# A change to a kernel

A Trainium2 kernel in Tile for eight cores. Each change is traced through the code before it is run; then its result is given, and at the end why.

## The inputs

From the reference program:

~~~python
D_MODEL = 1024
BATCH = 1
SEQ = 1024
DEPTH = 2
DEC_BATCH = 1
DEC_SEQ = 512
PAST_LEN = 128
N_META = 16
HEAD_DIM = 64
BLOCK = 128
WINDOW = 128
ROPE_THETA = 10000.0
EPS = 1e-6
NEG_INF = -1e30
A_WIDTH = D_MODEL // 2
A_HEADS = A_WIDTH // HEAD_DIM
A_KV_HEADS = A_HEADS // 4
A_GROUP = A_HEADS // A_KV_HEADS
B_WIDTH = D_MODEL - A_WIDTH
B_VDIM = 2 * HEAD_DIM
B_HEADS = B_WIDTH // B_VDIM
MIX_WIDTH = A_WIDTH + B_WIDTH
A_Q = A_HEADS * HEAD_DIM
A_KV = A_KV_HEADS * HEAD_DIM
B_QK = 2 * B_HEADS * HEAD_DIM
IN_SIZES = (A_Q, A_KV, A_KV, A_WIDTH, B_QK, B_QK, B_WIDTH, B_WIDTH)
IN_WIDTH = A_Q + 2 * A_KV + A_WIDTH + 2 * B_QK + 2 * B_WIDTH
kernel_name = 'hymba_style_window_gqa_diff_attn_encoder'
_drawn_inputs = setup_float32
def setup_float32(seed: int = 0) -> dict:
    key = jax.random.key(0)
    ks = jax.random.split(key, 14)
    f32 = jnp.float32
    return {
        'x_prompt': jax.random.normal(ks[0], (BATCH, SEQ, D_MODEL), f32),
        'x_sample': jax.random.normal(ks[1], (DEC_BATCH, DEC_SEQ, D_MODEL), f32),
        'meta_tokens': jax.random.normal(ks[2], (N_META, D_MODEL), f32),
        'w_in': jax.random.normal(ks[3], (DEPTH, D_MODEL, IN_WIDTH), f32) * D_MODEL ** -0.5,
        'w_out': jax.random.normal(ks[4], (DEPTH, MIX_WIDTH, D_MODEL), f32) * MIX_WIDTH ** -0.5,
        'pre_norm_g': 1.0 + 0.02 * jax.random.normal(ks[5], (DEPTH, D_MODEL), f32),
        'post_norm_g': 1.0 + 0.02 * jax.random.normal(ks[6], (DEPTH, D_MODEL), f32),
        'sink_logits': 0.5 * jax.random.normal(ks[7], (DEPTH, A_HEADS), f32),
        'lambda_q1': 0.1 * jax.random.normal(ks[8], (DEPTH, HEAD_DIM), f32),
        'lambda_k1': 0.1 * jax.random.normal(ks[9], (DEPTH, HEAD_DIM), f32),
        'lambda_q2': 0.1 * jax.random.normal(ks[10], (DEPTH, HEAD_DIM), f32),
        'lambda_k2': 0.1 * jax.random.normal(ks[11], (DEPTH, HEAD_DIM), f32),
        'subln_g': 1.0 + 0.02 * jax.random.normal(ks[12], (DEPTH, B_VDIM), f32),
    }
def setup_float32(seed=0):
    import zlib
    import numpy as np
    out = dict(_drawn_inputs(seed))
    spreads = {}
    factors = {}
    for name, (base, spread) in spreads.items():
        noise = np.random.default_rng([zlib.crc32(name.encode()), seed]).standard_normal(out[name].shape)
        drawn = base * np.exp(spread * noise) if base else spread * noise
        out[name] = __import__('jax').numpy.asarray(drawn.astype(out[name].dtype))
    for name, factor in factors.items():
        out[name] = (out[name] * factor).astype(out[name].dtype)
    return out
def setup_inputs():
    return {k: jnp.asarray(v).astype(jnp.bfloat16) for k, v in setup_float32(0).items()}
~~~

## The kernel

This version passes the check below. Parts that the changes do not touch are left out, as marked.

~~~python
# ... lines 1 to 4 stand in the diff
from concourse import mybir
F32 = mybir.dt.float32
BF = mybir.dt.bfloat16
ALU = mybir.AluOpType
ACTF = mybir.ActivationFunctionType
AX = mybir.AxisListType
NC8 = ("core_a", "core_b", "hbm")
GROUPS = [list(range(8))]
EPS = 1e-6
T = 196
LOADSETS = "natural_log_exp_and_others"
def input_shard_spec():
    return {
        "x_prompt": (None, NC8, None),
        "x_sample": (None, NC8, None),
        "meta_tokens": (NC8, None),
# ... lines 21 to 49 left out
def kernel(tc, ins, outs):
    nc = tc.nc
    V, A, P, G = nc.vector, nc.scalar, nc.tensor, nc.gpsimd
    tab_d = nc.inline_tensor(_tables(), name="ropetab")
    cst_d = nc.inline_tensor(_consts(), name="constmat")
    FS = {"P": 128, "S": 68}
    T0 = {"P": 0, "S": 128}
    SC = 0.125
    def after(d, trig):
        tc.add_manual_dep(
            d.ins, trig.ins.name,
            mybir.DependencyInfo(mybir.DependencyClass.Sync, mybir.DependencyReason.DATA),
            reason="dma order")
    with tc.sbuf_pool(name="const", bufs=1) as cp, \
            tc.sbuf_pool(name="wts", bufs=1) as wp, \
            tc.sbuf_pool(name="act", bufs=1) as ap, \
            tc.sbuf_pool(name="dbl", bufs=2) as dp, \
            tc.psum_pool(name="ps", bufs=1) as pp:
        def big(name):
            return pp.tile([128, 2, 512], F32, name=name, tag="big", bufs=2)
        def acc(name, dt=F32):
            return pp.tile([128, 512 if dt == F32 else 1024], dt, name=name, tag="acc", bufs=3)
        def misc(name, dt=F32):
# ... lines 73 to 91 stand in the diff
            w_in, w_out = ins["w_in"], ins["w_out"]
            w_specs = {"kv": (512, 256), "bk": (1792, 512), "bv": (2304, 512), "aq": (0, 512), "bq": (1280, 512),
                       "ag": (768, 512), "bg": (2816, 512)}
            W = {}
            def load_w(l, nm):
                off, n = w_specs[nm]
                if nm in ("aq", "ag"):
                    W[nm[1], l] = wp.tile([128, 8, 1024], BF, name=f"w_{nm}{l}", tag=f"w_{nm}")
                if nm[1] in "qg":
# ... lines 101 to 106 left out
                return [nc.sync.dma_start(out=t[:, :, :], in_=src[:, :, off:off + n])]
# ... lines 108 to 114 left out
            nc.gpsimd.dma_start(out=vrow2[0:16, :], in_=ins["post_norm_g"].rearrange("l (c p) -> (l c) p", p=128))
            nc.gpsimd.dma_start(out=vrow2[16:18, :], in_=ins["subln_g"][:, :])
            sinkt = cp.tile([128, 2], BF, name="sinkt")
            nc.gpsimd.dma_start(out=sinkt[:], in_=ins["sink_logits"].rearrange("l o -> (l o)").partition_broadcast(128))
            lamv = cp.tile([128, 4, 128], BF, name="lamv")
            for i, nm in enumerate(("lambda_q1", "lambda_k1", "lambda_q2", "lambda_k2")):
                nc.gpsimd.dma_start(out=lamv[:, i, :], in_=ins[nm].rearrange("l d -> (l d)").partition_broadcast(128))
            pgb = cp.tile([128, 1024], BF, name="pgb")
            nc.gpsimd.dma_start(out=pgb[:], in_=ins["post_norm_g"][1].partition_broadcast(128))
# ... lines 124 to 130 left out
                pv = misc(f"pvec{r0}", BF)
                n = r1 - r0
                P.transpose(pv[:, 0:n], (vrow2 if r0 else vrow)[:], ident[0:n, 0:n])
                V.tensor_copy(vec[:, r0:r1], pv[:, 0:r1 - r0])
            vectors(0, 16)
            def pre_g(l, c):
                return vec[:, 8 * l + c:8 * l + c + 1]
            def post_g(l, c):
# ... lines 139 to 145 stand in the diff
            G.memset(RL[:], 1.0)
            for s in "SP":
                G.memset(Q["A", s][64:128, :, :], 0.0)
                G.memset(Q["B", s][0:64, :, :], 0.0)
            G.memset(sndv[:, :, 128:129], 1.0)
            G.memset(sndv[:, :, 193:194], 1.0)
            G.memset(VBs[:, 0:4, 128:129], 1.0)
            G.memset(VAs[:, 0:4, 64:65], 1.0)
            G.memset(PQ[:, 288:400], 0.0)
            PAs = {s: ap.tile([128, FS[s] // 16 if s == "P" else 4, 3, 128], BF, name=f"PA{s}") for s in "PS"}
            for s, nb in (("S", 4), ("P", 8)):
                G.memset(PAs[s][:, 0, 0, :], 0.0)
                G.memset(PAs[s][:, nb - 1, 2, :], 0.0)
# ... lines 159 to 161 left out
            def newT(d, nm, s, l, bufs=2):
                d[s] = dp.tile([128, 8, FS[s]], BF, name=f"{nm}{s}{l}", tag=f"{nm}{s}", bufs=bufs)
                return d[s]
            for s, x, n in (("S", xb, 68), ("P", xa, 128)):
                F = FS[s]
                newT(xT, "xT", s, 0), newT(hT, "hT", s, 0), newT(sq, "sq", s, 0, 1)
                pt = acc(f"ptx{s}", BF)
                ptv = pt[:, 0:8 * F].rearrange("p (c t) -> p c t", t=F)
                for c in range(8):
                    P.transpose(ptv[:, c, :], x[0:n, 128 * c:128 * c + 128], ident[0:n, 0:n])
                g_b = vec[:, 0:8].unsqueeze(2).to_broadcast([128, 8, F])
                A.activation(sq[s][:], ptv, ACTF.Square)
                V.tensor_tensor(hT[s][:], ptv, g_b, ALU.mult)
                V.tensor_copy(xT[s][:], ptv)
# ... lines 176 to 179 left out
            sublns = cp.tile([128, 2], F32, name="sublns")
# ... lines 181 to 183 left out
            def small_vectors():
                vectors(16, 34)
                for l in range(2):
                    V.tensor_scalar(sublns[:, l:l + 1], vec[:, 32 + l:33 + l], 1.0 - lam_init[l], None, ALU.mult)
                lprod = cp.tile([128, 2, 2, 64], F32, name="lprod")
                V.tensor_tensor(lprod[:].rearrange("p a l d -> p a (l d)"), lamv[:, 0::2, :], lamv[:, 1::2, :], ALU.mult)
# ... lines 190 to 196 left out
            for l in range(2):
                if l == 0:
                    rstd, cs, rtk, ys = {}, {}, {}, {}
                def prenorm(s, l=l):
                    F = FS[s]
# ... lines 202 to 208 left out
                    r = dp.tile([128, n], F32, name=f"rstd{s}{l}", tag=f"rstd{s}", bufs=1)
# ... lines 210 to 212 left out
                    c2 = dp.tile([128, 2, F], BF, name=f"cs{s}{l}", tag=f"cs{s}", bufs=1)
                    V.tensor_tensor(c2[:], tab[:, :, T0[s]:T0[s] + F], rstd[s].unsqueeze(1).to_broadcast([128, 2, F]), ALU.mult)
                    cs[s] = c2
                def proj(out, w, n, s):
                    F = FS[s]
# ... lines 218 to 222 left out
                def rope(src, n, outf, s, name):
                    F = FS[s]
                    raw = dp.tile([128, 4, F], BF, name=name + "raw", tag="raw" + s)
                    A.activation(raw[:, 0:n, :], src, ACTF.Copy)
                    def fin():
                        t1 = dp.tile([128, 4, F], BF, name=name + "t1", tag="t1" + s)
                        t2 = dp.tile([128, 4, F], BF, name=name + "t2", tag="t2" + s)
                        pr = acc(f"{name}rot")
                        prv = pr[:, 0:n * F].rearrange("p (b t) -> p b t", t=F)
                        P.matmul(prv, rot, raw[:, 0:n, :], start=True, stop=True)
                        V.tensor_tensor(t1[:, 0:n, :], raw[:, 0:n, :], cs[s][:, 0, :].unsqueeze(1).to_broadcast([128, n, F]), ALU.mult)
# ... lines 234 to 256 stand in the diff
                        nsem[0] += 1
                        inc = cc.remote_dma_broadcast_einops(dst, src, remote_sem=sem, rearrange=pat)
                        cc.wait_inc(sem, inc, acquire=[dst])
                        return cc.last_trigger
                    done = {}
                    def stage_kv(s):
                        t = proj(big(f"pkv{s}{l}")[:, 0, :], W["kv", l], 2 if s == "S" else 1, s)
                        F = FS[s]
                        def out_ak(t1, t2):
                            akc = dp.tile([128, F], BF, name=f"akc{s}{l}", tag=f"akc{s}", bufs=1)
                            V.tensor_tensor(akc[:], t1[:, 0, :], t2[:, 0, :], ALU.add)
                            V.tensor_copy(sndk[s][0:64, 0:4, :], akc[0:64, :].unsqueeze(1).to_broadcast([64, 4, F]))
                            V.tensor_copy(sndk[s][0:64, 4:8, :], akc[64:128, :].unsqueeze(1).to_broadcast([64, 4, F]))
                            if s == "S":
                                avc = dp.tile([128, F], BF, name=f"avc{l}", tag="avc", bufs=1)
                                V.tensor_tensor(avc[:], t[:, 1, :], rstd[s], ALU.mult)
                                V.tensor_copy(sav[:, 0:4, :], avc[0:64, :].unsqueeze(1).to_broadcast([64, 4, F]))
                                V.tensor_copy(sav[:, 4:8, :], avc[64:128, :].unsqueeze(1).to_broadcast([64, 4, F]))
                                a2a(rav[:], sav[:])
                        return rope(t[:, 0:1, :], 1, out_ak, s, f"ak{s}{l}")
                    def stage_bk(s):
                        t = proj(big(f"pbk{s}{l}")[:, 0, :], W["bk", l], 4, s)
                        def out_bk(t1, t2):
                            V.tensor_tensor(sndk[s][64:128, 0::2, :], t1[0:64], t2[0:64], ALU.add)
                            done["k", s] = V.tensor_tensor(sndk[s][64:128, 1::2, :], t1[64:128], t2[64:128], ALU.add)
                            a2a(K[s][:], sndk[s][:])
                        return rope(t, 4, out_bk, s, f"bk{s}{l}")
                    def stage_q(s, h):
                        nm = "aq" if h == 0 else "bq"
                        t = proj(big(f"pq{h}{s}{l}")[:, 0, :], W[nm, l], 4, s)
                        def out_q(t1, t2):
                            for e in range(2):
                                r = slice(64 * e, 64 * e + 64)
                                done["q" + str(h), s] = V.tensor_tensor(sndq[s][64 * h:64 * h + 64, e::2, :], t1[r], t2[r], ALU.add)
                            r = slice(64 * h, 64 * h + 64)
                            a2a(Q["AB"[h], s][r], sndq[s][r])
                        return rope(t, 4, out_q, s, f"q{h}{s}{l}")
                    def stage_v(s):
                        t = big(f"pv{s}{l}")
                        F = FS[s]
# ... lines 297 to 303 left out
                        def fin():
                            if s == "S":
                                V.tensor_tensor(sbv[:, 0::2, :], tv, rstd[s].unsqueeze(1).to_broadcast([128, 4, F]), ALU.mult)
                                done["v", s] = V.tensor_copy(sbv[:, 1::2, :], sbv[:, 0::2, :])
                                a2a(rbv[:], sbv[:])
                                return
                            sv = sndv[:].rearrange("p (a b) f -> p a b f", b=4)
                            avt = t[:, 1, 0:128].rearrange("p (a d) -> p a d", d=64).unsqueeze(2).to_broadcast([128, 2, 4, 64])
                            A.activation(sv[:, :, :, 129:193], avt, ACTF.Copy, scale=rtk[s])
                            bvt = t[:, 0, :].rearrange("p (a d) -> p a d", d=128)
                            V.tensor_scalar(sndv[:, 0::2, 0:128], bvt, rtk[s], None, ALU.mult)
                            done["v", s] = V.tensor_copy(sndv[:, 1::2, 0:128], sndv[:, 0::2, 0:128])
                            a2a(rvP[:], sndv[:])
                        return fin
                    gate = {}
                    def stage_gate(s, h):
                        F = FS[s]
                        if h == 0:
                            gate[s] = dp.tile([128, 8, F], BF, name=f"gate{s}{l}", tag=f"gate{s}", bufs=1)
                        t = proj(big(f"pg{h}{s}{l}")[:, 0, :], W["ag" if h == 0 else "bg", l], 4, s)
                        F = FS[s]
                        def fin():
                            z = dp.tile([128, 4, F], BF, name=f"z{s}{l}{h}", tag="z" + s)
                            e = dp.tile([128, 4, F], F32, name=f"e{s}{l}{h}", tag="e" + s, bufs=1)
                            V.tensor_tensor(z[:], t, rstd[s].unsqueeze(1).to_broadcast([128, 4, F]), ALU.mult)
                            V.tensor_scalar(e[:], z[:], -40.0, None, ALU.max)
                            A.activation(e[:], e[:], ACTF.Exp, scale=-1.0)
                            A.activation(e[:], e[:], ACTF.Ln, bias=epst[:, 1:2])
                            sg = dp.tile([128, 4, F], BF, name=f"sg{s}{l}{h}", tag="sg" + s)
                            A.activation(sg[:], e[:], ACTF.Exp, scale=-1.0)
                            def fin2():
                                V.tensor_tensor(gate[s][:, 4 * h:4 * h + 4, :], sg[:], z[:], ALU.mult)
                            return fin2
                        return fin
                    Kx = ap.tile([128, 640], BF, name=f"Kx{l}", tag="Kx")
                    rvx = ap.tile([128, 640], BF, name=f"rvx{l}", tag="rvx")
                    rax = ap.tile([64, 640], BF, name=f"rax{l}", tag="rax")
                    def unpack(dst, src, n):
                        V.tensor_copy(dst[:, 0:512].rearrange("p (r t) -> p r t", t=64), src[0:n, :, 0:64])
                        V.tensor_copy(dst[:, 512:640].rearrange("p (r t) -> p r t", t=16), src[0:n, :, 52:68])
                    def operands_S():
                        unpack(rax, rav, 64)
                        unpack(rvx, rbv, 128)
                        for j0, n in ((0, 4), (4, 1)):
                            pt = acc(f"pvt{l}{j0}", BF)
                            ptv = pt[:].rearrange("p (c t) -> p c t", t=256)
                            for i in range(n):
                                c = slice(128 * (j0 + i), 128 * (j0 + i) + 128)
                                P.transpose(ptv[:, i, 0:128], rvx[:, c], ident)
                                P.transpose(ptv[:, i, 128:192], rax[:, c], ident[0:64, 0:64])
                            if j0 == 0:
                                A.activation(VBs[:, 0:4, 0:128], ptv[:, :, 0:128], ACTF.Copy)
                                V.tensor_copy(VAs[:, 0:4, 0:64], ptv[:, :, 128:192])
                            else:
                                for i in range(2):
                                    V.tensor_scalar(VBs[:, 4 + i, 0:128], ptv[:, 0, 0:128], vm[:, i:i + 1], None, ALU.mult)
                                    V.tensor_scalar(VAs[:, 4 + i, 0:64], ptv[:, 0, 128:192], vm[:, i:i + 1], None, ALU.mult)
                    NB = {"P": 8, "S": 4}
                    def ksrc(s, j):
                        if j == NB[s]:
                            return Kx[:, 512:640]
                        return K["P"][:, j, :] if s == "P" else Kx[:, 128 * j:128 * j + 128]
                    def vsrc(h, s, j):
# ... lines 367 to 371 left out
                        return rvP[:, j, 129:194] if h == "A" else rvP[:, j, 0:129]
                    def qsrc(h, s, b0, b1):
                        q = Q[h, s]
# ... lines 375 to 377 left out
                    def put(s, half, dst0, dst1, src, rl, n):
# ... lines 379 to 381 left out
                        if s == "P":
                            m = V.tensor_tensor(t[:, dst0:dst1, :], src, rlb, ALU.mult)
                        else:
                            V.tensor_tensor(t[:, 2 * dst0:2 * dst1:2, :], src[0:64], rlb[0:64], ALU.mult)
                            m = V.tensor_tensor(t[:, 2 * dst0 + 1:2 * dst1:2, :], src[64:128], rlb[64:128], ALU.mult)
                        done["o" + half, s] = m
                    def send_o(s, half):
                        dst = (ra if half == "A" else rb)[s]
                        return a2a(dst[0:128 if s == "P" else 64], so[half, s][:])
                    def steps_A(s):
                        nb = NB[s]
                        ro = 0 if s == "P" else 8
                        so["A", s] = dp.tile([128 if s == "P" else 64, 8, 64], BF, name=f"soA{s}{l}", tag=f"soA{s}", bufs=1)
# ... lines 395 to 406 left out
                        def scores(j0):
# ... lines 408 to 421 left out
                            V.tensor_tensor(pm, pm, masks.unsqueeze(1).to_broadcast([128, 2, 2, 128]), ALU.mult)
# ... lines 423 to 442 left out
                    def steps_B(s):
                        nb = NB[s]
                        ro = 12 if s == "P" else 20
                        so["B", s] = dp.tile([128 if s == "P" else 64, 8, 128], BF, name=f"soB{s}{l}", tag=f"sndq{s}" if s == "P" else "soBS", bufs=1)
                        ntile = (nb + 2) // 3
                        accs, first, pbs = {}, {}, {}
                        def scores(j):
                            t = big(f"sb{l}{s}{j}")
                            for h in range(nb // 4):
                                P.matmul(t[:, h, :], ksrc(s, j), qsrc("B", s, 4 * h, 4 * h + 4), start=True, stop=True)
                            pb = dp.tile([128, 1024], BF, name=f"pb{l}{s}{j}", tag="pb", bufs=3)
                            A.activation(pb[:, 0:nb * 128], t[:, 0:nb // 4, :].rearrange("p a t -> p (a t)"), ACTF.Exp, scale=SC)
                            pbs[j] = pb
                        def outputs(j):
                            for b in range(nb):
# ... lines 458 to 460 left out
                                m = P.matmul(accs[g][:, 129 * i:129 * i + 129], pbs[j][:, 128 * b:128 * b + 128], vsrc("B", s, j),
                                             start=(j == 0 and i == 0), stop=(j == nb), skip_group_check=True)
                                if j == nb and (i == 2 or b == nb - 1):
# ... lines 464 to 467 left out
                                    put(s, "B", 3 * g, 3 * g + n, v[:, :, 0:128], rl, n)
                            if j == nb:
                                send_o(s, "B")
                        return [(lambda j=j: scores(j), lambda j=j: outputs(j)) for j in range(nb + 1)]
                    def pipeline(steps, extra={}):
                        for i in range(len(steps) + 2):
                            if i < len(steps):
                                steps[i][0]()
                            if i in extra:
                                extra[i]()
                            if i >= 2:
                                steps[i - 2][1]()
                    def step_metas():
                        groups = []
                        def scores():
                            ms = misc("ms")
                            col = 0
                            for h, w in (("B", 129), ("A", 65)):
                                for s in "PS":
                                    c0 = 64 + 2 * (s == "S")
                                    qm = Q[h, "S"][:, :, c0:c0 + 2]
                                    tl = []
                                    for j in (range(NB[s] + 1) if h == "B" else (0, NB[s])):
                                        P.matmul(ms[:, col:col + 16], ksrc(s, j), qm, start=True, stop=True)
                                        tl.append((j, col))
                                        col += 16
# ... lines 494 to 500 stand in the diff
                            mo = misc("mo")
                            off = 0
# ... lines 503 to 508 stand in the diff
                                    V.reciprocal(rl, mo[0:16, off + 128:off + 129])
                                    V.tensor_scalar(smb[:, si, :], mo[0:16, off:off + 128], rl, None, ALU.mult)
                                else:
                                    V.tensor_scalar(rl, mo[0:16, off + 64:off + 65], es[0:16, l:l + 1], None, ALU.add)
                                    V.reciprocal(rl, rl)
                                    V.tensor_scalar(sma[:, si, :], mo[0:16, off:off + 64], rl, None, ALU.mult)
                                off += w
                            a2a(ra["S"][64:68], sma[:], "R (S p) a f -> S (a p) R f")
                            a2a(rb["S"][64:68], smb[:], "R (S p) a f -> S (a p) R f")
                        return [(scores, outputs)]
                    og = {}
                    ow = {}
                    def owner_diff(s):
                        n = FS[s] if (l == 0 or s == "P") else 64
                        b = rb[s]
                        dd = dp.tile([128, 4, 128], F32, name=f"dd{l}{s}", tag="dd", bufs=1)
                        V.scalar_tensor_tensor(dd[0:n], b[0:n, 1::2, :], nlam[0:n, l:l + 1], b[0:n, 0::2, :], ALU.mult, ALU.add)
                        dsq = dp.tile([128, 4, 128], F32, name=f"dsq{l}{s}", tag="dsq", bufs=1)
                        A.activation(dsq[0:n], dd[0:n], ACTF.Square)
                        dss = dp.tile([128, 4], F32, name=f"dss{l}{s}", tag="dss")
                        V.tensor_reduce(dss[0:n], dsq[0:n], AX.X, ALU.add)
                        rsqrt(dss[0:n], dss[0:n], 128, n)
                        dn = dp.tile([128, 4, 128], BF, name=f"dn{l}{s}", tag="dn")
                        V.tensor_tensor(dn[0:n], dd[0:n], dss[0:n].unsqueeze(2).to_broadcast([n, 4, 128]), ALU.mult)
                        ow[s] = dn
                    def owner_T(s):
                        n = FS[s] if (l == 0 or s == "P") else 64
                        og[s] = dp.tile([128, 8, FS[s]], BF, name=f"og{s}{l}", tag=f"og{s}", bufs=1)
                        pt = misc(f"pt{s}{l}", BF)
                        ptv = pt[:].rearrange("p (c t) -> p c t", t=128)
                        a2 = ra[s][0:n].rearrange("p r d -> p (r d)")
                        for c in range(4):
# ... lines 541 to 549 stand in the diff
                        pog = dp.tile([128, 8, F], BF, name=f"pog{s}{l}", tag=f"pog{s}", bufs=1)
                        for c0 in range(0, 8, 2):
                            t = acc(f"po{s}{l}{c0}")
                            tv = t[:, 0:2 * F].rearrange("p (b t) -> p b t", t=F)
# ... lines 554 to 559 stand in the diff
                        def fin1(l=l):
                            pso = misc(f"pso{s}{l}")
                            for c in range(8):
                                P.matmul(pso[:, 0:F], ones, sq2[:, c, :], start=(c == 0), stop=(c == 7))
# ... lines 564 to 569 stand in the diff
                            for h in range(2):
                                cs4 = slice(4 * h, 4 * h + 4)
                                V.tensor_tensor(pog[:, cs4, :], pog[:, cs4, :], rs2[:].unsqueeze(1).to_broadcast([128, 4, F]), ALU.mult)
                                V.tensor_tensor(x1[:, cs4, 0:F], pog[:, cs4, :], xo[:, cs4, 0:F], ALU.add)
                                if l == 0:
                                    A.activation(sq[s][:, cs4, :], x1[:, cs4, :], ACTF.Square)
                                    for c in range(4 * h, 4 * h + 4):
                                        V.tensor_scalar(hT[s][:, c, :], x1[:, c, :], pre_g(1, c), None, ALU.mult)
                        return fin1
                    x1s = {}
                    def to_tokens(dst, s):
                        n = 128 if s == "P" else 64
                        pt = acc("x1t" + s, BF)
# ... lines 583 to 594 stand in the diff
                        yss = dp.tile([128, 1], F32, name=f"yss{s}", tag="yss")
                        tv = t[0:n].rearrange("p a b -> p (a b)")
                        A.activation(jk[0:n], tv, ACTF.Square, accum_out=yss[0:n])
                        rsqrt(yss[0:n], yss[0:n], 1024, n)
                        yn = dp.tile([128, 1024], BF, name=f"yn{s}", tag="yn", bufs=1)
                        V.scalar_tensor_tensor(yn[0:n], tv, yss[0:n], pgb[0:n], ALU.mult, ALU.mult)
                        V.tensor_tensor(ys[s][:], yn[0:n], x1s[s][:], ALU.add)
                    def run(items):
                        pend = []
                        for it in list(items) + [None] * 3:
                            new = [it()] if it else []
                            pend = [f for f in [g() for g in pend] if callable(f)] + new
                    def k_(f, *a):
                        return lambda: f(*a)
                    def with_loads(f, args, key, *loads):
                        def go():
                            g = f(*args)
                            def h():
                                r = g()
                                for nm in loads:
                                    for d in (load_wout(l) if nm == "out" else load_w(l, nm)):
                                        after(d, done[key])
                                return r
                            return h
                        return go
                    def smalls():
                        g = stage_q("S", 1)
                        def h():
                            r = g()
                            small_vectors()
                            return r
                        return h
                    attn = steps_A("S") + steps_B("S")
                    if l == 0:
                        prenorm("S"), prenorm("P")
                        run([k_(stage_kv, "S"), k_(stage_kv, "P"), k_(stage_bk, "S"),
# ... lines 631 to 675 stand in the diff
                inc = cc.remote_dma_broadcast_einops(eb[:], ys["S"][:], remote_sem=cc.sems[1], repeat="R p f -> S p R f")
                cc.wait_inc(cc.sems[1], inc, acquire=[eb[:]])
                inc = cc.remote_dma_broadcast_einops(ea[:], ys["P"][:], remote_sem=cc.sems[0], repeat="R p f -> S p R f")
                cc.wait_inc(cc.sems[0], inc, acquire=[ea[:]])
            nc.scalar.dma_start(out=outs[1][0].rearrange("(r p) d -> p r d", p=64), in_=eb[:])
            nc.sync.dma_start(out=outs[0][0].rearrange("(r p) d -> p r d", p=128), in_=ea[:])
~~~

## The check

Each version is built for the chip and then run in the instruction-level simulator with its race detector on. The run must end, and the outputs must be finite and agree with the reference within bounds. A version can fail by a data race, a semaphore race, a deadlock, NaN or inf, wrong values, a read of memory that it has not written, or a refusal by the build. The simulator fills memory that was never written with NaN and refuses most reads of bytes that still belong to an earlier tile. Tile gives a tile its slot at its first write; tiles of one tag take their slots in the order in which the code first writes them, while other ready work may be reordered; a deadlock over slots is found when the kernel is built.

## Change 1, to the kernel above

~~~diff
--- before.py
+++ after.py
@@ -1,4 +1,5 @@
 import math
+from contextlib import ExitStack
 import numpy as np
 import ml_dtypes
 import concourse.bass as bass
@@ -73,19 +74,41 @@
             return pp.tile([128, 512 if dt == F32 else 1024], dt, name=name, tag="misc", bufs=1)
         A.preload_act_table_set(LOADSETS)
         with tc.manual_schedule():
+            def open_collective(l):
+                sndk, sndq, K, ra, rb = {}, {}, {}, {}, {}
+                for s in "SP":
+                    F = FS[s]
+                    sndk[s] = dp.tile([128, 8, F], BF, name=f"sndk{s}{l}", tag=f"sndk{s}", bufs=1)
+                    sndq[s] = dp.tile([128, 8, F], BF, name=f"sndq{s}{l}", tag=f"sndq{s}", bufs=1)
+                    K[s] = dp.tile([128, 8, F], BF, name=f"K{s}{l}", tag=f"K{s}", bufs=1)
+                    ra[s] = dp.tile([F, 8, 64], BF, name=f"ra{s}{l}", tag=f"ra{s}", bufs=1)
+                    rb[s] = dp.tile([F, 8, 128], BF, name=f"rb{s}{l}", tag=f"rb{s}", bufs=1)
+                F = FS["S"]
+                sbv = dp.tile([128, 8, F], BF, name=f"sbv{l}", tag="sbv", bufs=1)
+                sav = dp.tile([64, 8, F], BF, name=f"sav{l}", tag="sav", bufs=1)
+                rbv = dp.tile([128, 8, F], BF, name=f"rbv{l}", tag="rbv", bufs=1)
+                rav = dp.tile([64, 8, F], BF, name=f"rav{l}", tag="rav", bufs=1)
+                rvP = dp.tile([128, 8, 194], BF, name=f"rvP{l}", tag="rvP", bufs=1)
+                shared = [K["S"][:], K["P"][:], rbv[:], rav[:], rvP[:], ra["S"][:], ra["P"][:], rb["S"][:], rb["P"][:]]
+                shared += [Q[h, s][64 * (h == "B"):64 * (h == "B") + 64] for h in "AB" for s in "PS"]
+                cc = stack.enter_context(tc.collective(replica_groups=GROUPS, shared_outs=shared, sems=15 if l == 0 else 13))
+                return (sndk, sndq, K, ra, rb, sbv, sav, rbv, rav, rvP), cc
+            Q = {(h, s): ap.tile([128, 8, FS[s]], BF, name=f"Q{h}{s}") for h in "AB" for s in "PS"}
+            stack = ExitStack()
+            opened = [open_collective(0)]
             xa = ap.tile([128, 1024], BF, name="xa", tag="xa")
             xb = ap.tile([68, 1024], BF, name="xb", tag="xb")
             cst = cp.tile([128, 642], BF, name="cst")
             vrow = cp.tile([16, 128], BF, name="vrow")
             vrow2 = cp.tile([18, 128], BF, name="vrow2")
+            nc.scalar.dma_start(out=xb[64:66, :], in_=ins["meta_tokens"][:, :])
+            nc.scalar.dma_start(out=xb[66:68, :], in_=ins["meta_tokens"][:, :])
             pid = nc.scalar.partition_id()
             tab = cp.tile([128, 2, T], F32, name="tab")
             nc.scalar.dma_start(out=tab[:], in_=tab_d[bass.ds(pid, 1), :, :, :].rearrange("o p a t -> (o p) a t"))
             nc.sync.dma_start(out=xb[0:64, :], in_=ins["x_sample"][0])
             nc.sync.dma_start(out=cst[:], in_=cst_d[:, :])
             nc.sync.dma_start(out=xa[:], in_=ins["x_prompt"][0])
-            nc.gpsimd.dma_start(out=xb[64:66, :], in_=ins["meta_tokens"][:, :])
-            nc.gpsimd.dma_start(out=xb[66:68, :], in_=ins["meta_tokens"][:, :])
             nc.gpsimd.dma_start(out=vrow[:], in_=ins["pre_norm_g"].rearrange("l (c p) -> (l c) p", p=128))
             masks = cst[:, 384:640].rearrange("p (d t) -> p d t", t=128)
             ident, rot, ones = cst[:, 0:128], cst[:, 128:256], cst[:, 256:384]
@@ -139,7 +162,6 @@
                 return vec[:, 16 + 8 * l + c:16 + 8 * l + c + 1]
             VBs = ap.tile([128, 6, 129], BF, name="VBs")
             VAs = ap.tile([128, 6, 65], BF, name="VAs")
-            Q = {(h, s): ap.tile([128, 8, FS[s]], BF, name=f"Q{h}{s}") for h in "AB" for s in "PS"}
             RL = ap.tile([128, 2, 32], F32, name="RL")
             sndv = ap.tile([128, 8, 194], BF, name="sndvP")
             PQ = ap.tile([128, 400], BF, name="PQ")
@@ -234,23 +256,8 @@
                         V.tensor_tensor(t2[:, 0:n, :], prv, cs[s][:, 1, :].unsqueeze(1).to_broadcast([128, n, F]), ALU.mult)
                         return outf(t1, t2)
                     return fin
-                sndk, sndq, sbv, sav, K, rv, rav, ra, rb = {}, {}, {}, {}, {}, {}, {}, {}, {}
-                for s in "SP":
-                    F = FS[s]
-                    sndk[s] = dp.tile([128, 8, F], BF, name=f"sndk{s}{l}", tag=f"sndk{s}", bufs=1)
-                    sndq[s] = dp.tile([128, 8, F], BF, name=f"sndq{s}{l}", tag=f"sndq{s}", bufs=1)
-                    K[s] = dp.tile([128, 8, F], BF, name=f"K{s}{l}", tag=f"K{s}", bufs=1)
-                    ra[s] = dp.tile([F, 8, 64], BF, name=f"ra{s}{l}", tag=f"ra{s}", bufs=1)
-                    rb[s] = dp.tile([F, 8, 128], BF, name=f"rb{s}{l}", tag=f"rb{s}", bufs=1)
-                F = FS["S"]
-                sbv = dp.tile([128, 8, F], BF, name=f"sbv{l}", tag="sbv", bufs=1)
-                sav = dp.tile([64, 8, F], BF, name=f"sav{l}", tag="sav", bufs=1)
-                rbv = dp.tile([128, 8, F], BF, name=f"rbv{l}", tag="rbv", bufs=1)
-                rav = dp.tile([64, 8, F], BF, name=f"rav{l}", tag="rav", bufs=1)
-                rvP = dp.tile([128, 8, 194], BF, name=f"rvP{l}", tag="rvP", bufs=1)
-                shared = [K["S"][:], K["P"][:], rbv[:], rav[:], rvP[:], ra["S"][:], ra["P"][:], rb["S"][:], rb["P"][:]]
-                shared += [Q[h, s][64 * (h == "B"):64 * (h == "B") + 64] for h in "AB" for s in "PS"]
-                with tc.collective(replica_groups=GROUPS, shared_outs=shared, sems=15 if l == 0 else 13) as cc:
+                (sndk, sndq, K, ra, rb, sbv, sav, rbv, rav, rvP), cc = opened.pop() if opened else open_collective(l)
+                if True:
                     nsem = [0]
                     def a2a(dst, src, pat="R p S f -> S p R f"):
                         sem = cc.sems[nsem[0]]
@@ -494,7 +501,7 @@
                                     groups.append((h, w, s, tl))
                             A.activation(PQ[:, 0:288], ms[:, 0:288], ACTF.Exp, scale=SC)
                             for c0 in (224, 256):
-                                G.affine_select(PQ[:, c0:c0 + 16], PQ[:, c0:c0 + 16], [[1, 16]], ALU.is_ge, 0.0, base=112, channel_multiplier=-1)
+                                V.tensor_tensor(PQ[:, c0:c0 + 16], PQ[:, c0:c0 + 16], masks[:, 0, 112:128], ALU.mult)
                         def outputs():
                             sma = ap.tile([16, 2, 64], BF, name="sma")
                             smb = ap.tile([16, 2, 128], BF, name="smb")
@@ -503,6 +510,9 @@
                             for gi, (h, w, s, tl) in enumerate(groups):
                                 for i, (j, c0) in enumerate(tl):
                                     P.matmul(mo[:, off:off + w], PQ[:, c0:c0 + 128], vsrc(h, s, j), start=(i == 0), stop=(i == len(tl) - 1))
+                                off += w
+                            off = 0
+                            for gi, (h, w, s, tl) in enumerate(groups):
                                 rl = rls[0:16, 24 + gi:25 + gi]
                                 si = int(s == "S")
                                 if h == "B":
@@ -541,9 +551,11 @@
                             P.transpose(ptv[:, c, 0:n], a2[:, 128 * c:128 * c + 128], ident[0:n, 0:n])
                         for c in range(4):
                             P.transpose(ptv[:, 4 + c, 0:n], ow[s][0:n, c, :], ident[0:n, 0:n])
-                        V.tensor_tensor(og[s][:, 0:4, 0:n], ptv[:, 0:4, 0:n], gate[s][:, 0:4, 0:n], ALU.mult)
-                        V.scalar_tensor_tensor(og[s][:, 4:8, 0:n], ptv[:, 4:8, 0:n], sublns[:, l:l + 1], gate[s][:, 4:8, 0:n], ALU.mult, ALU.mult)
-                    def out0(s):
+                        def fin():
+                            V.tensor_tensor(og[s][:, 0:4, 0:n], ptv[:, 0:4, 0:n], gate[s][:, 0:4, 0:n], ALU.mult)
+                            V.scalar_tensor_tensor(og[s][:, 4:8, 0:n], ptv[:, 4:8, 0:n], sublns[:, l:l + 1], gate[s][:, 4:8, 0:n], ALU.mult, ALU.mult)
+                        return fin
+                    def out0(s, hook={}):
                         F = FS[s] if l == 0 else 64
                         wo = W["out", l]
                         sq2 = dp.tile([128, 8, F], BF, name=f"sqo{s}{l}", tag=f"sq{s}", bufs=1)
@@ -554,6 +566,8 @@
                             for c in range(c0, c0 + 2):
                                 for k in range(8):
                                     P.matmul(tv[:, c - c0, :], wo[:, k, 128 * c:128 * c + 128], og[s][:, k, 0:F], start=(k == 0), stop=(k == 7))
+                            if c0 in hook:
+                                hook[c0]()
                             A.activation(sq2[:, c0:c0 + 2, :], tv, ACTF.Square)
                             for c in range(c0, c0 + 2):
                                 A.activation(pog[:, c, :], tv[:, c - c0, :], ACTF.Copy, scale=post_g(l, c))
@@ -564,6 +578,8 @@
                             rs2f = dp.tile([128, F], F32, name=f"rs2f{s}{l}", tag=f"rs2f{s}", bufs=1)
                             rs2 = dp.tile([128, F], BF, name=f"rs2{s}{l}", tag=f"rs2{s}", bufs=1)
                             rsqrt(rs2[:], pso[:, 0:F], 1024, tmp=rs2f[:])
+                            return lambda: fin2(l, rs2)
+                        def fin2(l, rs2):
                             xo, x1 = xT[s], newT(xT, "xT", s, l + 1)
                             if l == 0:
                                 newT(hT, "hT", s, 1), newT(sq, "sq", s, 1, 1)
@@ -583,12 +599,14 @@
                         for c in range(8):
                             P.transpose(pt[0:n, 128 * c:128 * c + 128], xT[s][:, c, 0:n], ident)
                         A.activation(dst[:], pt[0:n, :], ACTF.Copy)
-                    def out1(s):
+                    def out1(s, hook={}):
                         n = 128 if s == "P" else 64
                         wo = W["out", 1]
                         ys[s] = ap.tile([n, 1024], BF, name="y" + s)
                         t = big(f"py{s}")
                         for k in range(8):
+                            if k in hook:
+                                hook[k]()
                             for h in range(2):
                                 P.matmul(t[0:n, h, :], og[s][:, k, 0:n], wo[:, k, 512 * h:512 * h + 512], start=(k == 0), stop=(k == 7))
                         jk = dp.tile([128, 1024], BF, name=f"jk{s}", tag="pb", bufs=3)
@@ -631,45 +649,70 @@
                              with_loads(stage_bk, ("P",), ("k", "P"), "ag"), k_(stage_q, "S", 0),
                              with_loads(stage_q, ("P", 0), ("q0", "P"), "bg"), smalls, k_(stage_q, "P", 1),
                              k_(stage_v, "S"), with_loads(stage_v, ("P",), ("v", "P"), "out"),
-                             k_(stage_gate, "S", 0), k_(stage_gate, "P", 0)])
+                             ])
                         def loads1():
                             for nm in ("kv", "bk", "aq"):
                                 after(load_w(1, nm)[0], done["oB", "S"])
                         unpack(Kx, K["S"], 128)
                         attn += steps_A("P") + step_metas() + steps_B("P")
-                        pipeline(attn, {1: operands_S, 10: loads1, 21: lambda: owner_diff("S")})
+                        pend = []
+                        def gates_a():
+                            pend.append(stage_gate("S", 0))
+                            pend.append(stage_gate("P", 0))
+                            flush()
+                        def flush():
+                            pend[:] = [f for f in [g() for g in pend] if callable(f)]
+                        pipeline(attn, {1: gates_a, 2: operands_S, 3: flush, 4: flush, 10: loads1, 21: lambda: owner_diff("S")})
                         for nm in ("bq", "bv"):
                             after(load_w(1, nm)[0], done["oB", "P"])
-                        run([k_(stage_gate, "S", 1), k_(stage_gate, "P", 1)])
+                        f, h = stage_gate("S", 1), stage_gate("P", 1)
                         for nm in ("ag", "bg"):
                             load_w(1, nm)
-                        owner_T("S")
-                        fS = out0("S")
-                        owner_diff("P")
+                        f = f()
+                        o = owner_T("S")
+                        h = h()
+                        f()
+                        o()
+                        fS = out0("S", {4: lambda: (owner_diff("P"), h())})
+                        oP = owner_T("P")
+                        oP()
+                        fS = fS()
                         fS()
-                        owner_T("P")
                         fP = out0("P")
                     else:
                         prenorm("S")
-                        fP()
-                        run([k_(stage_kv, "S"), k_(stage_bk, "S"), k_(stage_q, "S", 0), k_(stage_q, "S", 1), k_(stage_v, "S")])
+                        run([k_(stage_kv, "S"), k_(stage_bk, "S"), fP, k_(stage_q, "S", 0), k_(stage_q, "S", 1), k_(stage_v, "S")])
                         prenorm("P")
-                        run([k_(stage_kv, "P"), k_(stage_bk, "P"), k_(stage_q, "P", 0), k_(stage_q, "P", 1),
-                             with_loads(stage_v, ("P",), ("v", "P"), "out"), k_(stage_gate, "S", 0), k_(stage_gate, "S", 1)])
+                        def q0P():
+                            g = stage_q("P", 0)
+                            def fin():
+                                g()
+                                unpack(Kx, K["S"], 128)
+                            return fin
+                        run([k_(stage_kv, "P"), k_(stage_bk, "P"), q0P, k_(stage_q, "P", 1),
+                             with_loads(stage_v, ("P",), ("v", "P"), "out")])
                         x1s["P"] = ap.tile([128, 1024], BF, name="x1P", tag="xa")
-                        to_tokens(x1s["P"], "P")
-                        unpack(Kx, K["S"], 128)
                         attn += steps_A("P") + steps_B("P")
-                        pipeline(attn, {1: operands_S, 19: lambda: owner_diff("S")})
-                        run([k_(stage_gate, "P", 0), k_(stage_gate, "P", 1)])
-                        owner_T("S")
-                        fS = out0("S")
-                        owner_diff("P")
+                        pend = []
+                        def gates_S():
+                            pend.append(stage_gate("S", 0))
+                            pend.append(stage_gate("S", 1))
+                            flush()
+                        def flush():
+                            pend[:] = [f for f in [g() for g in pend] if callable(f)]
+                        pipeline(attn, {1: operands_S, 8: gates_S, 9: flush, 10: flush, 12: lambda: to_tokens(x1s["P"], "P"), 19: lambda: owner_diff("S")})
+                        f, h = stage_gate("P", 0), stage_gate("P", 1)
+                        o = owner_T("S")
+                        o()
+                        f, h = f(), h()
+                        fS = out0("S", {4: lambda: (owner_diff("P"), f(), h())})
+                        oP = owner_T("P")
+                        oP()
+                        fS = fS()
                         fS()
-                        owner_T("P")
                         ys["S"] = ap.tile([64, 1024], BF, name="yS", tag="xb")
-                        to_tokens(ys["S"], "S")
-                        out1("P")
+                        out1("P", {5: lambda: to_tokens(ys["S"], "S")})
+                stack.close()
             ea = wp.tile([128, 8, 1024], BF, name="ea", tag="w_aq")
             eb = wp.tile([64, 8, 1024], BF, name="eb", tag="w_ag")
             with tc.collective(replica_groups=GROUPS, shared_outs=[ea[:], eb[:]], sems=2) as cc:
~~~

### Trace

1. Hunks in order.
 - The import gains `ExitStack`.
 - `open_collective(l)` takes the tile calls, `shared` and `tc.collective`. `Q` and layer 0's opening move to the top. The meta rows of `xb` load from `nc.scalar`.
 - The old `Q` line and the `with` are removed; `opened.pop()` or a fresh opening replaces them.
 - `G.affine_select` on `PQ` becomes `V.tensor_tensor` with `masks[:, 0, 112:128]`.
 - The `mo` matmuls are split from the `mo` reads (tag `misc`).
 - `owner_T` returns `fin`; `out0` and `out1` gain `hook`; `fin1` splits into `fin1` and `fin2`.
 - The schedules of both layers change (tags `big`, `acc`, `misc`, `z`, `e`, `sg`, `gate`), with `stack.close()` at the end.

2. Is the lifetime of the collectives the same? `stack.close()` is indented as a statement of the `for l` body, so it runs after each layer. Layer 0 is entered at the top and closed before layer 1 calls `open_collective(1)`; the last collective opens after both. `stack` and `Q` are bound before `opened = [open_collective(0)]`. Semaphores in layer 0: sav 1, K 2, Q 4, V 2, oA 2, oB 2, metas 2, which makes 15. Layer 1 drops the metas, 13. Both match `sems=15 if l == 0 else 13`.

3. Can a peer's write meet a local one now that layer 0 is open during setup? The shared part of `Q["A", s]` is partitions 0-63, and the memset covers `[64:128]`; for B the halves swap. They are disjoint. `K`, `ra`, `rb`, `rbv`, `rav` and `rvP` are first tiles of their tags, so no earlier owner exists. The names returned by the tuple match those used by `a2a` callers; the dropped `rv` has no use in the printed lines.

4. Meta rows: `xb[64:66]` and `xb[66:68]` are bf16 plain copies, legal on the ACT queue, disjoint from `xb[0:64]`. The transposes still read `x[0:68]` with all rows written.

5. Does the mask equal the affine select? The old form keeps `112 + col - p >= 0`, so p <= 112+col. Columns by hand: B/P takes 9×16 = 0..143, B/S 5×16 = 144..223, A/P j=0 sits at 224, its meta block at 240, A/S j=0 at 256, meta at 272. So 224 and 256 are key block 0 against meta queries that stand at positions 112..127 of the block before. What is `masks[:, 0]`? `_consts` is left out. `G.memset(PAs[s][:, 0, 0, :], 0.0)` and `[:, nb - 1, 2, :]` zero the edges, and B scores put keys on partitions with a range of query blocks moving. Read with key block as the second index, slot 0 is the query block before the key block; its mask is p <= t, and t = 112..127 gives the old condition. The other reading, query block as that index, would give p >= t and wrong values. `scores(j0)` is hidden, yet `qsrc(h, s, b0, b1)` taking a range of blocks per key block favours the first. This stays a residual risk. Operands are both bf16 in SBUF starting at partition 0, legal for VectorE.

6. `mo`: offsets are 0, 129, 258, 323, end 388, inside a 512-column bank. Group 1's `start` clears the bits of group 0, which is read only later. Does that lose data? The Trainium skill's PSUM page says first_mm clears bits and not data, and each group is complete before the next starts. The `ms` tile already does eighteen `start=True` matmuls into one bank before one read. `off = 0` is reset, and the second loop's `off += w` stays. No corruption.

7. `big`, two slots, in layer 0 at i=1. Scores(0) and scores(1) own both slots. Gate S takes slot 0, gate P slot 1; the score exps are emitted inside `scores` (visible for B; for A the mask that follows works on the result). `flush()` at once emits both `z` multiplies, so scores(2) finds slot 0's reader already queued. At i=2 `operands_S` writes `VBs` and `VAs` before `steps[0][1]()`, the first reader. At i=3 `flush` runs `fin2`, and i=4 is empty. Layer 1, i=8: same shape with S,0 and S,1. `zS` and `sgS` have two slots and hold two tiles; `eS` has one, and e0's last reader (the second Exp) is emitted before e1's write. No cycle.

8. `acc`, three slots, with `to_tokens` at i=12 of layer 1. B/P needs three accumulators for its nine outputs; an extra tile inside that span would block. B/S has 5 steps and B/P 9. With `scores(j0)` in pairs, A/S has 2 and A/P 4, so B/P starts at step 11 and its outputs at i=13. `x1tP` is written at 12 and released by the ACT copy in the same call. With 3 and 5 A steps the outputs start later still. B/S's two tiles end by i=8 or 9. A's tags are hidden, but two tiles for eight 65-wide blocks plus this one make three.

9. `misc`, one slot, end of layer 0. `owner_T("S")` writes ptS; `h()` and `f()` touch no PSUM; `o()` reads ptS. Then out0's `acc` loop: t0, t2, t4, t6; t6 reuses t0, whose activations stand before it. The hook at 4 runs `owner_diff("P")` and the P gate's `fin2`. Then ptP, `oP()`, and only then psoS in `fS()`. No two live misc tiles overlap. Gate S half 1 is written by `f()` before `o()`; gate P half 1 in the hook before `oP()`.

10. Layer 1 ending: both S gate halves come from i=8 to 9, before `o()`. `f, h = f(), h()` makes them `fin2`s; the hook calls them along with `owner_diff("P")`, before `oP()`. `fS()` twice runs `fin1` then `fin2`, which sets `xT["S"]` before `to_tokens(ys["S"], "S")` at k=5 of `out1("P")`. Those transposes go to an `acc` bank, not the two banks of `pyP`, so the running sums survive.

11. The deferred `fP` in layer 1: `fin1(l=l)` holds 0 and passes it to `fin2(l, rs2)`. In `run`, item 3 calls `fin1`; during item 4 the returned lambda runs `fin2`, making `hT["P"]` and `sq["P"]` before `prenorm("P")`. S projections in between read only S tiles.

12. `unpack(Kx, K["S"], 128)` moves into `q0P`'s `fin`. Each core sent K S in the earlier `run`, so the wait on VectorE depends on nothing behind it. Kx of layer 0 has no readers left. `load_w(1, "ag")` follows both half-1 projections, so the reallocated weight tile has no untraced reader.

13. No certain fault appears. The riskiest access is `masks[:, 0, 112:128]`, supported by the PAs edge memsets under the key-block reading; next is the `acc` tile at i=12, closed by the step count. The forecast is a pass, with wrong values as the leading alternative.

Verdict before the run: it passes the check (chance of passing: 82 in 100).

### Result

The version passed the check.

## Why change 1 passed

A near version deadlocked:

~~~text
concourse.bass_interp.DeadlockException: Deadlock detected!
Tile sam0S_766 (needed by I-767, InstMatmult from kernel.py::437) is waiting for a slot of tag 'big' of pool 'ps' (bufs=2); all of that tag's slots are held by pg0P0_733, pg0S0_699.
If the tiles on a line above must be live at the same time, raise bufs= for their tag or give some of them another tag.
Core 0, ins I-768, InstActivation from kernel.py::438 deadlocked waiting for instruction I-767, InstMatmult from kernel.py::437 to complete in instruction I-768
Core 0, ins I-774, InstMatmult from kernel.py::359 deadlocked waiting for instruction I-767, InstMatmult from kernel.py::437 to start in instruction I-774
[cut]
~~~

From that version to this one:

~~~diff
--- before.py
+++ after.py
@@ -660,4 +660,5 @@
                             pend.append(stage_gate("S", 0))
                             pend.append(stage_gate("P", 0))
+                            flush()
                         def flush():
                             pend[:] = [f for f in [g() for g in pend] if callable(f)]
@@ -697,4 +698,5 @@
                             pend.append(stage_gate("S", 0))
                             pend.append(stage_gate("S", 1))
+                            flush()
                         def flush():
                             pend[:] = [f for f in [g() for g in pend] if callable(f)]
~~~

The easiest place to break is the gates moved into `pipeline`. `big` has `bufs=2`, and `gates_a` at i=1 fills both slots with `pg0S0` and `pg0P0`. Only `V.tensor_tensor(z[:], t, ...)` in `stage_gate`'s `fin` reads those tiles. The added `flush()` issues both multiplies at i=1, so the slots come free before the scores of i=2.

Without that line the multiplies are first issued at i=3. The near version's message names both gate tiles as holders and `sam0S_766`, needed by matmult I-767, as the waiter. I-774, likely a transpose of `operands_S`, waits for I-767 to start.

The return edge is likely this one, since the message is cut: the `z` multiplies stand on VectorE behind `operands_S`'s `V.tensor_copy(VAs[:, 0:4, 0:64], ...)`, which needs those transposes. Under `tc.manual_schedule()` PE and VectorE issue their instructions in the order written, so the ring closes.

The deciding rule comes from the code and the message: under `tc.manual_schedule()`, when all of a tag's slots are held, their last readers must not all be queued behind work that depends on the next tile's first write. The second added `flush()` does the same for `gates_S` at i=8 of layer 1; that half alone is not run. Such a build yields no program for a chip.

The trace in hindsight. The forecast was right. Step 7 decided it: the immediate `flush()` queues each slot's reader before the next scores.

Step 8 is false in "A/S has 2": `sam0S`, requested after the i=1 gates and before `operands_S`'s transposes, shows scores of a third A/S step at i=2. Its fallback of 3 and 5 steps fits; A/P's count stays unprinted. With it B/P begins at step 13, outputs at i=15.

Step 9 is false in "`h()` and `f()` touch no PSUM": `h = h()` runs `fin`, which reads the `big` tile `t`. No `misc` tile is involved.

Step 5's mask reading rested on left-out `_consts`, step 8's `acc` count on left-out A lines; the pass settles both for this check.

To carry over. When work that fills every slot of a PSUM tag is moved into a software pipeline with deferred readers, check that those readers are issued before the next step asks for that tag, and not behind work that depends on that step.
